# A change to a kernel

A Trainium2 kernel in Tile for eight cores. Each change is traced through the code before it is run; then its result is given, and at the end why.

## The inputs

From the reference program:

~~~python
D_MODEL = 2048
BATCH = 1
SEQ = 1024
DEPTH = 1
CHUNK = 64
EPS = 1e-6
D_A = D_MODEL // 2
A_HEADS = 8
A_DK = D_A // A_HEADS
A_DV = D_A // A_HEADS
D_B = D_MODEL // 2
CONV_W = 3
N_BRANCH = 2
IN_SIZES = (D_A, D_A, D_A, D_A, D_B, D_B, D_B, D_B)
IN_COLS = sum(IN_SIZES)
kernel_name = "hgrn2_shortconv_gated_hybrid"
_drawn_inputs = setup_float32
def setup_float32(seed: int = 0) -> dict:
    key = jax.random.key(0)
    ks = jax.random.split(key, 16)
    f32 = jnp.float32
    nrm = lambda k, shape, scale: (jax.random.normal(k, shape, f32) * scale)
    return {
        "x": nrm(ks[0], (BATCH, SEQ, D_MODEL), 1.0),
        "c": nrm(ks[1], (BATCH, D_MODEL), 1.0),
        "w_ada": nrm(ks[2], (DEPTH, D_MODEL, 3 * D_MODEL), D_MODEL ** -0.5),
        "b_ada": nrm(ks[3], (DEPTH, 3 * D_MODEL), 0.02),
        "g_pre": 1.0 + nrm(ks[4], (DEPTH, D_MODEL), 0.02),
        "w_in": nrm(ks[5], (DEPTH, D_MODEL, IN_COLS), D_MODEL ** -0.5),
        "lb_logits": nrm(ks[6], (DEPTH + 1, D_A), 0.1),
        "g_head_a": 1.0 + nrm(ks[7], (DEPTH, A_DV), 0.02),
        "conv_w": nrm(ks[8], (DEPTH, CONV_W, D_B), CONV_W ** -0.5),
        "conv_b": nrm(ks[9], (DEPTH, D_B), 0.02),
        "w_up_a": nrm(ks[10], (DEPTH, D_A, D_MODEL), D_A ** -0.5),
        "w_up_b": nrm(ks[11], (DEPTH, D_B, D_MODEL), D_B ** -0.5),
        "w_merge": nrm(ks[12], (DEPTH, D_MODEL, N_BRANCH * D_MODEL), D_MODEL ** -0.5),
        "b_merge": nrm(ks[13], (DEPTH, N_BRANCH * D_MODEL), 0.02),
        "w_o": nrm(ks[14], (DEPTH, D_MODEL, D_MODEL), D_MODEL ** -0.5),
        "g_post": 1.0 + nrm(ks[15], (DEPTH, D_MODEL), 0.02),
    }
def setup_float32(seed=0):
    import zlib
    import numpy as np
    out = dict(_drawn_inputs(seed))
    spreads = {}
    factors = {'g_pre': 3.018,
     'lb_logits': 3.998,
     'g_head_a': 64.0,
     'conv_b': 37.842,
     'b_merge': 8.0,
     'g_post': 14.766}
    for name, (base, spread) in spreads.items():
        noise = np.random.default_rng([zlib.crc32(name.encode()), seed]).standard_normal(out[name].shape)
        drawn = base * np.exp(spread * noise) if base else spread * noise
        out[name] = __import__('jax').numpy.asarray(drawn.astype(out[name].dtype))
    for name, factor in factors.items():
        out[name] = (out[name] * factor).astype(out[name].dtype)
    return out
def setup_inputs():
    return {k: jnp.asarray(v).astype(jnp.bfloat16) for k, v in setup_float32(0).items()}
~~~

## The kernel

This version passes the check below.

~~~python
from concourse import mybir
import concourse.bass as bass
from concourse.libnrt import ArmIdentity, get_fabric
from concourse.masks import make_identity
BF = mybir.dt.bfloat16
F32 = mybir.dt.float32
U16 = mybir.dt.uint16
A = mybir.AluOpType
AF = mybir.ActivationFunctionType
G = [list(range(8))]
EPS = 1e-6
D = 2048
KT = 16
def input_shard_spec():
    ax = ("core_a", "core_b", "hbm")
    return {
        "w_up_a": (None, None, ax),
        "w_up_b": (None, None, ax),
        "g_head_a": (None, None),
    }
def kernel(tc, ins, outs):
    nc = tc.nc
    out = outs[0]
    x = ins["x"][0]
    w_ada = ins["w_ada"][0]
    w_in = ins["w_in"][0]
    w_merge = ins["w_merge"][0]
    w_o = ins["w_o"][0]
    pid = nc.sync.partition_id()
    with tc.sbuf_pool(name="sb", bufs=1) as sb, tc.sbuf_pool(name="wk", bufs=1) as wk, \
            tc.psum_pool(name="ps", bufs=1) as pp:
        def slot(i, shape, name, dt=BF):
            return sb.tile(shape, dt, name=name, tag=f"t{i}")
        def big(name, shape=None, dt=F32):
            return pp.tile(shape or [128, 512], dt, name=name, tag="big", bufs=4)
        def tr(name, shape, dt):
            return pp.tile(shape, dt, name=name, tag="tr", bufs=2)
        def sc(name, shape, dt=F32):
            return pp.tile(shape, dt, name=name, tag="sc", bufs=1)
        def ob(name, shape, dt=F32):
            return pp.tile(shape, dt, name=name, tag="ob", bufs=1)
        nosync = mybir.DependencyInfo(mybir.DependencyClass.NoSync, mybir.DependencyReason.DATA)
        sync = mybir.DependencyInfo(mybir.DependencyClass.Sync, mybir.DependencyReason.DATA)
        last = {}
        def keep(key, one):
            if key in last:
                tc.add_manual_dep(one.ins, last[key].ins.name, nosync, reason="issue order")
            last[key] = one
            return one
        def ld(out, in_):
            return keep("ld", nc.sync.dma_start(out=out, in_=in_))
        def ln_exp_tables():
            tc.add_manual_dep(nc.scalar.preload_act_table_set("natural_log_exp_and_others").ins, last["act"].ins.name, nosync,
                              reason="table order")
        def act(*a, **k):
            return keep("act", nc.scalar.activation(*a, **k))
        vec = sb.tile([16, 128], BF, name="vec")
        vecb = sb.tile([16, 128], BF, name="vecb")
        vecc = sb.tile([4, 128], BF, name="vecc")
        xr = [slot(12, [128, D], "xr0"), slot(13, [128, D], "xr1"), slot(14, [128, D], "xr2"), slot(18, [128, D], "xr3")]
        nc.scalar.dma_start(out=vec[:, :], in_=ins["c"][0].rearrange("(r p) -> r p", p=128))
        for i in range(2):
            ld(xr[i][:], x[128 * i:128 * i + 128, :])
        ld(vecb[:, :], ins["g_pre"][0].rearrange("(r p) -> r p", p=128))
        ld(xr[2][0:32, :], x[256:512, :][bass.ds(pid * 32, 32), :])
        ada = [slot(j, [128, 4, 512], f"ada{j}") for j in range(4)]
        ada_v = w_ada.rearrange("(k p) e -> p k e", p=128)
        ld(ada[0][:], ada_v[:, 0:4, bass.ds(pid * 512, 512)])
        ld(vecc[:, :], ins["b_ada"][0][bass.ds(pid * 512, 512)].rearrange("(r p) -> r p", p=128))
        for j in range(1, 4):
            ld(ada[j][:], ada_v[:, 4 * j:4 * j + 4, bass.ds(pid * 512, 512)])
        for q in range(2):
            ld(xr[3][32 * q:32 * q + 32, :], x[256 * (q + 2):256 * (q + 3), :][bass.ds(pid * 32, 32), :])
        wm = [slot(8 + j, [128, 4, 2, 256], f"wm{j}") for j in range(4)]
        wm_v = w_merge.rearrange("(k p) (b e) -> p k b e", p=128, b=2)
        def after(load, event):
            tc.add_manual_dep(load.ins, event.ins.name, sync, reason="the exchange takes the DMA engines first")
            return load
        def load_wm(j, b):
            return ld(wm[j][:, :, b, :], wm_v[:, 4 * j:4 * j + 4, b, bass.ds(pid * 256, 256)])
        for j in range(2):
            load_wm(j, 0)
        vec2 = sb.tile([11, 128], BF, name="vec2")
        ld(vec2[0:2, :], ins["lb_logits"][:, bass.ds(pid * 128, 128)])
        ld(vec2[2:3, :], ins["g_head_a"][:, :])
        ld(vec2[3:6, :], ins["conv_w"][0][:, bass.ds(pid * 128, 128)])
        ld(vec2[6:7, :], ins["conv_b"][:, bass.ds(pid * 128, 128)])
        bm_src = ins["b_merge"][0].rearrange("(b c) -> b c", b=2)
        for b in range(2):
            ld(vec2[7 + 2 * b:9 + 2 * b, :], bm_src[b][bass.ds(pid * 256, 256)].rearrange("(r p) -> r p", p=128))
        ident = sb.tile([128, 128], BF, name="ident")
        make_identity(nc, ident[:])
        ones = sb.tile([128, 128], BF, name="ones")
        nc.gpsimd.memset(ones[:], 1.0)
        onef = wk.tile([128, 128], F32, name="onef", tag="b")
        nc.gpsimd.memset(onef[:], 1.0)
        eps = sb.tile([128, 1], F32, name="eps")
        nc.vector.memset(eps[:], EPS)
        def dv(one):
            return keep("dve", one)
        vps = sc("vps", [128, 16], BF)
        nc.tensor.transpose(vps[:], vec[:], ident[0:16, 0:16])
        Vc = sb.tile([128, 16], F32, name="Vc")
        dv(nc.vector.tensor_copy(Vc[:], vps[:]))
        ct_ = sb.tile([128, 16], F32, name="ct_")
        act(ct_[:], Vc[:], AF.Tanh, scale=0.5)
        ln_exp_tables()
        c2 = sb.tile([128, 16], F32, name="c2")
        dv(nc.vector.scalar_tensor_tensor(c2[:], ct_[:], 1.0, Vc[:], A.add, A.mult))
        cs = sb.tile([128, 16, 2], BF, name="cs")
        dv(nc.vector.tensor_scalar(cs[:, :, 0], c2[:], 0.5, None, A.mult))
        dv(nc.vector.scalar_tensor_tensor(cs[:, :, 1], c2[:], 0.5, cs[:, :, 0], A.mult, A.subtract))
        xT = [big(f"xT{j}", [128, 4, 256], BF) for j in range(4)]
        for i in range(2):
            for k in range(KT):
                nc.tensor.transpose(xT[k // 4][:, k % 4, 128 * i:128 * i + 128], xr[i][:, 128 * k:128 * k + 128], ident[:])
        dg = wk.tile([128, 4, 128], F32, name="dg", tag="lf")
        rps = sc("rps", [128, 352])
        Rt = wk.tile([128, 352], F32, name="Rt", tag="th")
        xR = sb.tile([128, KT, 256], F32, name="xR", tag="ys1")
        ss = [sb.tile([128, 1], F32, name=f"xss{i}") for i in range(4)]
        COL = [0, 128, 256, 288]
        ROWS = [128, 128, 32, 64]
        def sq(i):
            rows = ROWS[i]
            junk = slot(15 + i if i < 3 else 19, [128, D], f"junk{i}")
            if i != 1:
                act(junk[0:rows, :], xr[i][0:rows, :], AF.Square, accum_out=ss[i][0:rows, :])
            else:
                dv(nc.vector.scalar_tensor_tensor(junk[0:rows, :], xr[i][0:rows, :], 1.0, xr[i][0:rows, :],
                                                  A.mult, A.mult, accum_out=ss[i][0:rows, :]))
        def rstd(i):
            rows = ROWS[i]
            ln = sb.tile([128, 1], F32, name=f"xln{i}")
            act(ln[0:rows, :], ss[i][0:rows, :], AF.Ln, scale=1.0 / D, bias=eps[0:rows, :])
            rs = sb.tile([128, 1], F32, name=f"xrs{i}")
            act(rs[0:rows, :], ln[0:rows, :], AF.Exp, scale=-0.5)
            dv(nc.vector.tensor_scalar(dg[0:rows, i, 0:rows], ident[0:rows, 0:rows], rs[0:rows, 0:1], None, A.mult))
            return nc.tensor.matmul(rps[:, COL[i]:COL[i] + rows], onef[0:rows, :], dg[0:rows, i, 0:rows], start=True, stop=True,
                                    skip_group_check=True)
        xTo = [tr("xToA", [128, KT, 32], BF), tr("xToB", [128, KT, 64], BF)]
        xRo = [sb.tile([128, KT, 32], F32, name="xRoA", tag="ys0"), slot(15, [128, KT, 64], "xRoB", F32)]
        def own_t(i):
            rows = ROWS[2 + i]
            for k in range(KT):
                nc.tensor.transpose(xTo[i][:, k, :], xr[2 + i][0:rows, 128 * k:128 * k + 128], ident[0:rows, 0:rows])
        def own_r(i):
            lo, rows = COL[2 + i], ROWS[2 + i]
            dv(nc.vector.tensor_copy(Rt[:, lo:lo + rows], rps[:, lo:lo + rows]))
            dv(nc.vector.tensor_tensor(xRo[i][:], xTo[i][:], Rt[:, lo:lo + rows].unsqueeze(1).to_broadcast([128, KT, rows]),
                                       A.mult))
        sq(0)
        sq(1)
        rstd(0)
        rstd(1)
        dv(nc.vector.tensor_copy(Rt[:, 0:256], rps[:, 0:256]))
        own_t(0)
        sq(2)
        def xr_part(j):
            dv(nc.vector.tensor_tensor(xR[:, 4 * j:4 * j + 4, :], xT[j][:],
                                       Rt[:, 0:256].unsqueeze(1).to_broadcast([128, 4, 256]), A.mult))
        vpb = ob("vpb", [128, 16], BF)
        nc.tensor.transpose(vpb[:], vecb[:], ident[0:16, 0:16])
        V = sb.tile([128, 16], F32, name="V")
        dv(nc.vector.tensor_copy(V[:], vpb[:]))
        xr_part(0)
        xr_part(1)
        rstd(2)
        own_r(0)
        xr_part(2)
        xr_part(3)
        mps = ob("mps", [128, 4, 2])
        for k in range(KT):
            for c in range(4):
                nc.tensor.matmul(mps[:, c, :], ada[k // 4][:, k % 4, 128 * c:128 * c + 128], cs[:, k, :],
                                 start=(k == 0 and c == 0), stop=False, skip_group_check=True)
            if k == 0:
                for c in range(4):
                    nc.tensor.matmul(mps[:, c, 0:1], vecc[:], ident[0:4, c:c + 1], start=False, stop=False,
                                     skip_group_check=True)
        msb = sb.tile([128, 4, 2], F32, name="msb")
        keep("act", nc.scalar.copy(msb[:], mps[:]))
        mymod = sb.tile([128, 4], F32, name="mymod")
        mod_made = nc.gpsimd.tensor_tensor(mymod[:], msb[:, :, 0], msb[:, :, 1], A.add)
        mod = sb.tile([128, 8, 4], F32, name="mod")
        with tc.collective(replica_groups=G, shared_outs=[mod[:]], sems=1) as cc:
            (recv,) = cc.sems
            inc = cc.remote_dma_broadcast_einops(mod[:], mymod[:], remote_sem=recv, repeat="R p f -> S p R f")
            cc.wait_inc(recv, inc, acquire=[mod[:]])
        after(load_wm(2, 0), mod_made)
        load_wm(3, 0)
        for j in range(4):
            load_wm(j, 1)
        own_t(1)
        sq(3)
        modf = mod[:].rearrange("p r f -> p (r f)")
        gs = sb.tile([128, 16], F32, name="gs")
        dv(nc.vector.scalar_tensor_tensor(gs[:], modf[:, 16:32], 1.0, V[:], A.add, A.mult))
        hT = [sb.tile([128, 8, KT, 32], BF, name=f"hT{q}", tag=f"H{q}") for q in range(4)]
        h0v = hT[0][:].rearrange("p a b c -> p (a b c)").rearrange("p (k t) -> p k t", t=256)
        for k in range(KT):
            if k % 8 not in (1, 4, 6):
                dv(nc.vector.tensor_scalar(h0v[:, k, :], xR[:, k, :], gs[:, k:k + 1], modf[:, k:k + 1], A.mult, A.add))
            else:
                act(h0v[:, k, :], xR[:, k, :], AF.Identity, scale=gs[:, k:k + 1], bias=modf[:, k:k + 1])
        hown = sb.tile([128, 3, KT, 32], BF, name="hown", tag="xres")
        ht = sb.tile([128, KT, 32], F32, name="ht", tag="kz")
        nc.gpsimd.tensor_tensor(ht[:], xRo[0][:], gs[:].unsqueeze(2).to_broadcast([128, KT, 32]), A.mult)
        h_made = nc.gpsimd.tensor_tensor(hown[:, 0], ht[:], modf[:, 0:16].unsqueeze(2).to_broadcast([128, KT, 32]), A.add)
        rstd(3)
        own_r(1)
        for k in range(KT):
            act(hown[:, 1:3, k, :], xRo[1][:, k, :].rearrange("p (q t) -> p q t", q=2), AF.Identity,
                scale=gs[:, k:k + 1], bias=modf[:, k:k + 1])
        for qs in ((1,), (2, 3)):
            with tc.collective(replica_groups=G, shared_outs=[hT[q][:] for q in qs], sems=1) as cc:
                (recv,) = cc.sems
                inc = 0
                for q in qs:
                    inc += cc.remote_dma_broadcast_einops(hT[q][:], hown[:, q - 1], remote_sem=recv,
                                                          repeat="R p k t -> S p R k t")
                cc.wait_inc(recv, inc, acquire=[hT[q][:] for q in qs])
        def hk(q, k):
            return h0v[:, k, :] if q == 0 else hT[q][:, :, k, :]
        pm = sb.tile([128, 128], F32, name="pm")
        nc.gpsimd.memset(pm[:], 0.0)
        for s in (-96, -64, -32, 0, 32, 64, 96):
            nc.gpsimd.affine_select(out=pm[:], in_=pm[:], compare_op=A.not_equal, fill=1.0, base=s,
                                    pattern=[[-1, 128]], channel_multiplier=1)
        cmask = sb.tile([128, 4, 128], BF, name="cmask")
        nc.gpsimd.memset(cmask[:], 1.0)
        nc.gpsimd.affine_select(out=cmask[:], in_=cmask[:], compare_op=A.is_ge, fill=0.0, base=0,
                                pattern=[[0, 4], [1, 128]], channel_multiplier=-1)
        nc.gpsimd.memset(cmask[0:64, :, 64:128], 0.0)
        smask = sb.tile([128, 512], BF, name="smask")
        nc.gpsimd.memset(smask[:], 1.0)
        nc.gpsimd.memset(smask[:].rearrange("p (c t) -> p c t", t=64)[:, :, 0:1], 0.0)
        at = sb.tile([128, 4, 128], BF, name="at")
        kz = sb.tile([128, 4, 2, 128], BF, name="kz", tag="kz")
        nc.gpsimd.memset(at[:], 0.0)
        nc.gpsimd.memset(kz[:], 0.0)
        u = sb.tile([128, 2 + 1024], BF, name="u")
        nc.gpsimd.memset(u[:, 0:2], 0.0)
        SEG = [1, 2, 5, 6, 0, 3, 4, 7]
        w_in_v = w_in.rearrange("(k p) e -> p k e", p=128)
        win = {}
        def load_win(n):
            s = SEG[n]
            win[s] = slot((n + 4) % 8, [128, KT, 128], f"win{s}")
            return ld(win[s][:], w_in_v[:, :, bass.ds(pid * 128 + s * 1024, 128)])
        after(load_win(0), h_made)
        for n in range(1, 8):
            load_win(n)
        wg = [slot(18 + j, [128, 8, 256], f"wg{j}") for j in range(2)]
        for j in range(2):
            ld(wg[j][:], ada_v[:, 8 * j:8 * j + 8, bass.ds(pid * 256 + 4096, 256)])
        wu = [slot(12, [128, 8, 256], "wua"), slot(13, [128, 8, 256], "wub")]
        for b, nm in enumerate(("w_up_a", "w_up_b")):
            ld(wu[b][:], ins[nm][0].rearrange("(k p) e -> p k e", p=128))
        bg = sb.tile([128, 256], BF, name="bg")
        ld(bg[:], ins["b_ada"][:, bass.ds(pid * 256 + 4096, 256)].to_broadcast([128, 256]))
        gpo = sb.tile([128, 256], BF, name="gpo")
        ld(gpo[:], ins["g_post"][:, bass.ds(pid * 256, 256)].to_broadcast([128, 256]))
        xres = sb.tile([128, 4, 512], BF, name="xres", tag="xres")
        xq = x.rearrange("(q r) c -> r q c", q=4)
        for g in range(4):
            ld(xres[32 * g:32 * g + 32, :, :], xq[bass.ds(pid * 32, 32), :, 512 * g:512 * g + 512])
        wo_slots = [14, 16, 17, 19, 15, 18, 4, 5, 6, 7, 0, 1, 2, 3, 8, 9]
        wo = []
        def load_wo(lo, hi):
            for k in range(lo, hi):
                t = slot(wo_slots[k], [128, D], f"wo{k}")
                ld(t[:], w_o[128 * k:128 * k + 128, :])
                wo.append(t)
        ys = [sb.tile([128, 8, 2, 512], BF, name=f"ys{h}", tag=f"ys{h}") for h in range(2)]
        Sst = [sb.tile([128, 128], F32, name=f"S{i}") for i in range(2)]
        def proj(h, s, name):
            ps = big(f"{name}{h}")
            for qq in range(2):
                for k in range(KT):
                    nc.tensor.matmul(ps[:, 256 * qq:256 * qq + 256], win[s][:, k, :], hk(2 * h + qq, k),
                                     start=(k == 0), stop=(k == KT - 1))
            return ps
        def w5(name, dt=F32, tag=None):
            return wk.tile([128, 512], dt, name=name, tag=tag or name)
        def c3(ap):
            return ap.rearrange("p (c t) -> p c t", t=64)
        def merge(h):
            ps = {(b, c): big(f"mps{b}{c}") for b in range(2) for c in range(2)}
            for qq in range(2):
                for b in range(2):
                    for k in range(KT):
                        for c in range(2):
                            nc.tensor.matmul(ps[b, c][:, 256 * qq:256 * qq + 256], wm[k // 4][:, k % 4, b, 128 * c:128 * c + 128],
                                             hk(2 * h + qq, k), start=(k == 0), stop=(k == KT - 1))
                    if qq == 1:
                        for c in range(2):
                            t = wk.tile([128, 512], BF, name=f"mg{h}{b}{c}")
                            yield t, ps[b, c], b, c
        mg = {}
        def merge_tanh(h, t, ps, b, c):
            act(t[:], ps[:], AF.Tanh, scale=0.5, bias=bmh[:, 2 * b + c:2 * b + c + 1])
            mg[h, b, c] = t
        def half(h):
            fps = proj(h, 1, "f")
            th = w5("th")
            act(th[:], fps[:], AF.Tanh, scale=0.5)
            ln_exp_tables()
            ips = proj(h, 2, "i")
            lf = w5("lf")
            act(lf[:], th[:], AF.Ln, scale=h1[:, 0:1], bias=h2[:, 0:1])
            iT = w5("iT", BF)
            nc.scalar.copy(iT[:], ips[:])
            b = w5("b")
            nc.vector.tensor_tensor_scan(b[:], smask[:], lf[:], 0.0, A.mult, A.add)
            kk = w5("kk")
            nc.vector.tensor_scalar(kk[:], th[:], nh1[:, 0:1], h1[:, 0:1], A.mult, A.add)
            bm = w5("bm")
            nc.vector.tensor_tensor(c3(bm[:]), c3(b[:]), c3(b[:])[:, :, 31:32].to_broadcast([128, 8, 64]), A.subtract)
            bl = w5("bl")
            nc.vector.tensor_tensor(c3(bl[:]), c3(b[:])[:, :, 63:64].to_broadcast([128, 8, 64]), c3(b[:]), A.subtract)
            E4 = bl
            act(E4[:], bl[:], AF.Exp)
            E2 = w5("E2", tag="lf")
            act(E2[:], bm[:], AF.Exp, scale=-1.0)
            E1 = bm
            act(E1[:], bm[:], AF.Exp)
            E3 = b
            act(E3[:], b[:], AF.Exp)
            ko = w5("ko", BF)
            nc.vector.tensor_tensor(ko[:], kk[:], E4[:], A.mult)
            kr = w5("kr", BF)
            nc.vector.tensor_tensor(kr[:], kk[:], E2[:], A.mult)
            cps = proj(h, 5, "cc")
            cc_ = w5("cc_", tag="cv")
            nc.scalar.copy(cc_[:], cps[:])
            vt = tr("vt", [128, 4, 128], BF)
            for p in range(4):
                nc.tensor.transpose(vt[:, p, :], iT[:, 128 * p:128 * p + 128], ident[:])
            v = wk.tile([128, 4, 128], BF, name="v")
            nc.vector.tensor_copy(v[:], vt[:])
            vbp = proj(h, 6, "vb")
            o0 = 2 + 512 * h
            nc.vector.tensor_tensor(u[:, o0:o0 + 512], vbp[:], cc_[:], A.mult)
            kt_ = tr("kt_", [128, 4, 128], BF)
            for p in range(4):
                nc.tensor.transpose(kt_[:, p, :], ko[:, 128 * p:128 * p + 128], ident[:])
            nc.vector.tensor_copy(kz[0:64, :, 0, :], kt_[0:64])
            nc.vector.tensor_copy(kz[64:128, :, 1, :], kt_[64:128])
            cv = w5("cv")
            nc.scalar.activation(cv[:], u[:, o0:o0 + 512], AF.Identity, scale=cw[:, 2:3], bias=cw[:, 3:4])
            cv1 = cv
            nc.vector.scalar_tensor_tensor(cv1[:], u[:, o0 - 1:o0 + 511], cw[:, 1:2], cv[:], A.mult, A.add)
            cv2 = cv
            nc.vector.scalar_tensor_tensor(cv2[:], u[:, o0 - 2:o0 + 510], cw[:, 0:1], cv1[:], A.mult, A.add)
            qps = proj(h, 0, "q")
            qr = w5("qr", BF)
            nc.vector.tensor_tensor(qr[:], qps[:], E1[:], A.mult)
            qi = w5("qi", BF)
            nc.vector.tensor_tensor(qi[:], qps[:], E3[:], A.mult)
            Sb = wk.tile([128, 8, 128], BF, name="Sb")
            if h == 0:
                nc.vector.memset(Sst[0][:], 0.0)
            for g2 in range(2):
                ds = tr(f"ds{g2}", [128, 4, 128], F32)
                for c in range(4):
                    p = 2 * g2 + c // 2
                    nc.tensor.matmul(ds[:, c, :], kz[:, p, c % 2, :], v[:, p, :], start=True, stop=True)
                for c in range(4):
                    n = 4 * g2 + c
                    cur, nxt = Sst[n % 2], Sst[(n + 1) % 2]
                    if not (h == 0 and n == 0):
                        nc.scalar.copy(Sb[:, n, :], cur[:])
                    nc.vector.scalar_tensor_tensor(nxt[:], cur[:], E3[:, 64 * n + 63:64 * n + 64], ds[:, c, :], A.mult, A.add)
            zps = proj(h, 3, "z")
            tz = w5("tz")
            act(tz[:], zps[:], AF.Tanh, scale=0.5)
            zs = tz
            nc.vector.scalar_tensor_tensor(zs[:], tz[:], 1.0, zps[:], A.add, A.mult)
            scp = sc("scp", [128, 4, 128])
            for p in range(4):
                nc.tensor.matmul(scp[:, p, :], kr[:, 128 * p:128 * p + 128], qr[:, 128 * p:128 * p + 128], start=True, stop=True)
            nc.vector.copy_predicated(at[:], cmask[:].bitcast(U16), scp[:])
            bps = proj(h, 4, "bb")
            cb = cv2
            nc.vector.tensor_tensor(cb[:], bps[:], cv2[:], A.mult)
            op = ob("op", [128, 512])
            for p in range(4):
                first = h == 0 and p == 0
                nc.tensor.matmul(op[:, 128 * p:128 * p + 128], v[:, p, :], at[:, p, :], start=True, stop=False,
                                 skip_group_check=True)
                for e in range(2):
                    n = 2 * p + e
                    if first and e == 0:
                        continue
                    nc.tensor.matmul(op[:, 64 * n:64 * n + 64], Sb[:, n, :], qi[:, 64 * n:64 * n + 64], start=False,
                                     stop=True, skip_group_check=True)
            o2 = w5("o2", BF, tag="iT")
            nc.scalar.activation(o2[:], op[:], AF.Square)
            zbp = proj(h, 7, "zb")
            y = wk.tile([128, 2, 512], BF, name="y")
            tzb = w5("tzb")
            act(tzb[:], zbp[:], AF.Tanh, scale=0.5)
            ssp = sc("ssp", [128, 512])
            nc.tensor.matmul(ssp[:], ones[:], o2[:], start=True, stop=True)
            ln_exp_tables()
            ln = w5("rs")
            act(ln[:], ssp[:], AF.Ln, scale=1.0 / 128, bias=eps[:, 0:1])
            zbs = tzb
            nc.vector.scalar_tensor_tensor(zbs[:], tzb[:], 1.0, zbp[:], A.add, A.mult)
            rs = ln
            act(rs[:], ln[:], AF.Exp, scale=-0.5)
            nc.vector.tensor_tensor(y[:, 1, :], cb[:], zbs[:], A.mult)
            on = rs
            nc.vector.scalar_tensor_tensor(on[:], op[:], gh[:, 0:1], rs[:], A.mult, A.mult)
            nc.vector.tensor_tensor(y[:, 0, :], on[:], zs[:], A.mult)
            with tc.collective(replica_groups=G, shared_outs=[ys[h][:]], sems=1) as cc:
                (recv,) = cc.sems
                inc = cc.remote_dma_broadcast_einops(ys[h][:], y[:], remote_sem=recv, repeat="R p b t -> S p R b t")
                cc.wait_inc(recv, inc, acquire=[ys[h][:]])
        held = list(merge(0))
        vps2 = sc("vps2", [128, 11], BF)
        nc.tensor.transpose(vps2[:], vec2[:], ident[0:11, 0:11])
        V2 = sb.tile([128, 11], F32, name="V2")
        dv(nc.vector.tensor_copy(V2[:], vps2[:]))
        lbd = sb.tile([128, 1], F32, name="lbd")
        dv(nc.vector.tensor_tensor(lbd[:], V2[:, 0:1], V2[:, 1:2], A.subtract))
        lbt = sb.tile([128, 1], F32, name="lbt")
        bmh = sb.tile([128, 4], F32, name="bmh")
        dv(nc.vector.tensor_scalar(bmh[:], V2[:, 7:11], 0.5, None, A.mult))
        for one in held:
            merge_tanh(0, *one)
        act(lbt[:], lbd[:], AF.Tanh, scale=0.5)
        h1 = sb.tile([128, 1], F32, name="h1")
        dv(nc.vector.tensor_scalar(h1[:], lbt[:], -0.25, 0.25, A.mult, A.add))
        nh1 = sb.tile([128, 1], F32, name="nh1")
        dv(nc.vector.tensor_scalar(nh1[:], lbt[:], 0.25, -0.25, A.mult, A.add))
        h2 = sb.tile([128, 1], F32, name="h2")
        dv(nc.vector.tensor_scalar(h2[:], lbt[:], 0.25, 0.75, A.mult, A.add))
        gh = sb.tile([128, 1], F32, name="gh")
        dv(nc.vector.tensor_scalar(gh[:], V2[:, 2:3], 0.5, None, A.mult))
        cw = sb.tile([128, 4], F32, name="cw")
        dv(nc.vector.tensor_scalar(cw[:], V2[:, 3:7], 0.5, None, A.mult))
        half(0)
        csb = wk.tile([128, KT, 32], BF, name="csb", tag="qr")
        nc.vector.tensor_copy(csb[:], cs[:, :, 0:1].to_broadcast([128, KT, 32]))
        gps = big("gps", [128, 256])
        for k in range(KT):
            g = k % 4
            nc.tensor.matmul(gps[32 * g:32 * g + 32, :], csb[:, k, :], wg[k // 8][:, k % 8, :], start=(k < 4), stop=(k >= 12),
                             tile_position=(0, 32 * g))
        gsum = wk.tile([128, 256], F32, name="gsum", tag="kk")
        nc.scalar.copy(gsum[:], gps[:])
        gpt = big("gpt", [128, 256])
        nc.tensor.matmul(gpt[:], pm[:], gsum[:], start=True, stop=True)
        ga = wk.tile([128, 256], F32, name="ga", tag="tz")
        nc.vector.tensor_tensor(ga[:], gpt[:], bg[:], A.add)
        gb = wk.tile([128, 256], BF, name="gb", tag="tzb")
        nc.vector.scalar_tensor_tensor(gb[:], ga[:], 0.5, gpo[:], A.mult, A.mult)
        gall = slot(18, [128, 8, 256], "gall")
        with tc.collective(replica_groups=G, shared_outs=[gall[:]], sems=1) as cc:
            (recv,) = cc.sems
            inc = cc.remote_dma_broadcast_einops(gall[:], gb[:], remote_sem=recv, repeat="R p f -> S p R f")
            cc.wait_inc(recv, inc, acquire=[gall[:]])
        gp = sb.tile([128, 512], BF, name="gp")
        gallf = gall[:].rearrange("p r f -> p (r f)")
        for g in range(4):
            nc.vector.tensor_copy(gp[32 * g:32 * g + 32, :], gallf[32 * g:32 * g + 32, 512 * g:512 * g + 512])
        load_wo(0, 6)
        half(1)
        load_wo(6, 14)
        for one in merge(1):
            merge_tanh(1, *one)
        load_wo(14, 16)
        rr = [sb.tile([128, 8, 2, 32], BF, name=f"rr{q}") for q in range(4)]
        for h in range(2):
            for qq in range(2):
                q = 2 * h + qq
                mt = wk.tile([128, 8, 2, 32], BF, name="mt", tag=("qr", "qi", "y", "Sb")[q])
                for c in range(2):
                    part = []
                    for b in range(2):
                        ps = big("ups", [128, 256])
                        for k in range(8):
                            nc.tensor.matmul(ps[:], wu[b][:, k, 128 * c:128 * c + 128], ys[h][:, k, b, 256 * qq:256 * qq + 256],
                                             start=(k == 0), stop=(k == 7))
                        t = wk.tile([128, 256], F32, name=f"pp{b}", tag=("kk", "bl")[b])
                        nc.vector.scalar_tensor_tensor(t[:], mg[h, b, c][:, 256 * qq:256 * qq + 256], 1.0, ps[:], A.add, A.mult)
                        part.append(t)
                    nc.vector.tensor_tensor(mt[:, :, c, :], part[0][:].rearrange("p (s t) -> p s t", t=32),
                                            part[1][:].rearrange("p (s t) -> p s t", t=32), A.add)
                with tc.collective(replica_groups=G, shared_outs=[rr[q][:]], sems=1) as cc:
                    (recv,) = cc.sems
                    inc = cc.remote_dma_broadcast_einops(rr[q][:], mt[:], remote_sem=recv, rearrange="R p S c t -> S p R c t")
                    cc.wait_inc(recv, inc, acquire=[rr[q][:]])
        ln_exp_tables()
        place = {ArmIdentity(k, n=128).logical: ArmIdentity(k, n=128).pa for k in range(128)}
        fabric = get_fabric()
        def to_first(cc, recv, rv, q):
            for arm in tc.SwitchCoreId([mybir.EngineType.Pool, mybir.EngineType.SP], n=128):
                rank = arm.logical % 8
                first = place[arm.logical - rank]
                def mask(pa_):
                    return fabric.get_dma_mask(pa_.rid, int(pa_.se_id), first.rid, int(first.se_id))
                if rank == 0 and q == 0:
                    cc.wait_entry_barrier(synchronizes=[])
                if rank != 0:
                    cc.remote_dma(rv[:, rank, :], rv[:, 0, :], remote_sem=recv, pid=first.pnc, routing_id=first.rid,
                                  dma_engine_mask=mask(arm.pa))
                if rank == 0:
                    cc.wait_inc(recv, sum(bin(mask(place[arm.logical + r])).count("1") for r in range(1, 8)),
                                acquire=[rv[:, 1:8, :]])
                    for g in range(4):
                        nc.sync.dma_start(
                            out=out[0, 256 * q:256 * q + 256, 512 * g:512 * g + 512].rearrange("(r t) c -> t r c", t=32),
                            in_=rv[32 * g:32 * g + 32, :, :])
        def wproj(q, ps, lo, hi):
            for k in range(lo, hi):
                for g in range(4):
                    one = nc.tensor.matmul(ps[32 * g:32 * g + 32, :], rr[q][:, k // 2, k % 2, :],
                                           wo[k][:, 512 * g:512 * g + 512],
                                           start=(k == 0), stop=(k == KT - 1), tile_position=(0, 32 * g))
            return one
        def finish(q, ps, behind):
            jk = w5("jk", BF, tag="iT")
            ss = wk.tile([128, 1], F32, name="oss")
            nc.scalar.activation(jk[:], ps[:], AF.Square, accum_out=ss[:])
            pg = w5("pg", tag=("th", "lf")[q % 2])
            nc.vector.tensor_tensor(pg[:], ps[:], gp[:], A.mult)
            tot = sc("tot", [128, 1])
            mm = nc.tensor.matmul(tot[:], pm[:], ss[:], start=True, stop=True)
            if behind is not None:
                tc.add_manual_dep(mm.ins, behind.ins.name, nosync, reason="issue order")
            ln = wk.tile([128, 1], F32, name="oln")
            act(ln[:], tot[:], AF.Ln, scale=0.25 / D, bias=eps[:, 0:1])
            rs = wk.tile([128, 1], F32, name="ors")
            act(rs[:], ln[:], AF.Exp, scale=-0.5)
            nc.vector.scalar_tensor_tensor(rvs[q][:, 0, :], pg[:], rs[:, 0:1], xres[:, q, :], A.mult, A.add)
            to_first(cc, cc.sems[q], rvs[q], q)
        rvs = [sb.tile([128, 8, 512], BF, name=f"rv{q}", tag=f"H{q}") for q in range(4)]
        with tc.collective(replica_groups=G, shared_outs=[rv[:] for rv in rvs], sems=4) as cc:
            held = None
            for q in range(4):
                ps = big("wps")
                one = wproj(q, ps, 0, 6)
                if held is not None:
                    finish(q - 1, held, one)
                wproj(q, ps, 6, KT)
                held = ps
            finish(3, held, None)
~~~

## The check

Each version is built for the chip and then run in the instruction-level simulator with its race detector on. The run must end, and the outputs must be finite and agree with the reference within bounds. A version can fail by a data race, a semaphore race, a deadlock, NaN or inf, wrong values, a read of memory that it has not written, or a refusal by the build. The simulator fills memory that was never written with NaN and refuses most reads of bytes that still belong to an earlier tile. Tile gives a tile its slot at its first write; tiles of one tag take their slots in the order in which the code first writes them, while other ready work may be reordered; a deadlock over slots is found when the kernel is built. The race detector takes semaphore waits and drains, with what follows from them, as order. Queue order serves between TensorE's matmuls and transposes, except in the row-tile case below; on another engine it does not order a compute instruction's write after an earlier compute instruction's read, whatever the distance. It also counts as data races, when nothing orders them, two engines on one PSUM bank and 32-partition quadrant, reads included; two matmuls from different row tiles of one tiling mode into one bank and quadrant; and two Pool instructions in which different Q7 cores both read or both write the same 16 partitions, the cores being counted from each operand's start partition. A wait on an engine's compute instruction covers its earlier compute instructions. Most reads of SBUF or PSUM bytes last written under another tensor's name are refused, padding included.

## Change 1, to the kernel above

~~~diff
--- before.py
+++ after.py
@@ -54,6 +54,7 @@
                               reason="table order")
         def act(*a, **k):
             return keep("act", nc.scalar.activation(*a, **k))
+        last["act"] = nc.scalar.preload_act_table_set("natural_log_exp_and_others")
         vec = sb.tile([16, 128], BF, name="vec")
         vecb = sb.tile([16, 128], BF, name="vecb")
         vecc = sb.tile([4, 128], BF, name="vecc")
@@ -102,14 +103,17 @@
         nc.tensor.transpose(vps[:], vec[:], ident[0:16, 0:16])
         Vc = sb.tile([128, 16], F32, name="Vc")
         dv(nc.vector.tensor_copy(Vc[:], vps[:]))
-        ct_ = sb.tile([128, 16], F32, name="ct_")
-        act(ct_[:], Vc[:], AF.Tanh, scale=0.5)
-        ln_exp_tables()
+        ce = sb.tile([128, 16], F32, name="ce")
+        act(ce[:], Vc[:], AF.Exp, scale=-1.0)
+        cd = sb.tile([128, 16], F32, name="cd")
+        dv(nc.vector.tensor_scalar(cd[:], ce[:], 1.0, None, A.add))
+        cr = sb.tile([128, 16], F32, name="cr")
+        dv(nc.vector.reciprocal(cr[:], cd[:]))
+        cs = sb.tile([128, 16, 2], BF, name="cs")
+        dv(nc.vector.tensor_tensor(cs[:, :, 0], cr[:], Vc[:], A.mult))
         c2 = sb.tile([128, 16], F32, name="c2")
-        dv(nc.vector.scalar_tensor_tensor(c2[:], ct_[:], 1.0, Vc[:], A.add, A.mult))
-        cs = sb.tile([128, 16, 2], BF, name="cs")
-        dv(nc.vector.tensor_scalar(cs[:, :, 0], c2[:], 0.5, None, A.mult))
-        dv(nc.vector.scalar_tensor_tensor(cs[:, :, 1], c2[:], 0.5, cs[:, :, 0], A.mult, A.subtract))
+        dv(nc.vector.tensor_tensor(c2[:], cr[:], Vc[:], A.mult))
+        dv(nc.vector.tensor_tensor(cs[:, :, 1], c2[:], cs[:, :, 0], A.subtract))
         xT = [big(f"xT{j}", [128, 4, 256], BF) for j in range(4)]
         for i in range(2):
             for k in range(KT):
@@ -183,16 +187,18 @@
         mymod = sb.tile([128, 4], F32, name="mymod")
         mod_made = nc.gpsimd.tensor_tensor(mymod[:], msb[:, :, 0], msb[:, :, 1], A.add)
         mod = sb.tile([128, 8, 4], F32, name="mod")
-        with tc.collective(replica_groups=G, shared_outs=[mod[:]], sems=1) as cc:
-            (recv,) = cc.sems
-            inc = cc.remote_dma_broadcast_einops(mod[:], mymod[:], remote_sem=recv, repeat="R p f -> S p R f")
-            cc.wait_inc(recv, inc, acquire=[mod[:]])
+        with tc.collective(replica_groups=G, shared_outs=[mod[:]], sems=2) as mc:
+            recv, sent = mc.sems
+            inc = mc.remote_dma_broadcast_einops(mod[:], mymod[:], remote_sem=recv, repeat="R p f -> S p R f", local_sem=sent)
+            mc.wait_inc(recv, inc, acquire=[mod[:]])
         after(load_wm(2, 0), mod_made)
         load_wm(3, 0)
         for j in range(4):
             load_wm(j, 1)
-        own_t(1)
         sq(3)
+        warm = tr("warm", [128, 512], F32)
+        for _ in range(12):
+            nc.tensor.matmul(warm[:], ident[:], ada[3][:, 3, :], start=True, stop=True)
         modf = mod[:].rearrange("p r f -> p (r f)")
         gs = sb.tile([128, 16], F32, name="gs")
         dv(nc.vector.scalar_tensor_tensor(gs[:], modf[:, 16:32], 1.0, V[:], A.add, A.mult))
@@ -207,12 +213,15 @@
         ht = sb.tile([128, KT, 32], F32, name="ht", tag="kz")
         nc.gpsimd.tensor_tensor(ht[:], xRo[0][:], gs[:].unsqueeze(2).to_broadcast([128, KT, 32]), A.mult)
         h_made = nc.gpsimd.tensor_tensor(hown[:, 0], ht[:], modf[:, 0:16].unsqueeze(2).to_broadcast([128, KT, 32]), A.add)
-        rstd(3)
-        own_r(1)
-        for k in range(KT):
-            act(hown[:, 1:3, k, :], xRo[1][:, k, :].rearrange("p (q t) -> p q t", q=2), AF.Identity,
-                scale=gs[:, k:k + 1], bias=modf[:, k:k + 1])
-        for qs in ((1,), (2, 3)):
+        mc.wait_inc(sent, nc.gpsimd.remote_dma_broadcast_local_sem_inc, acquire_for_writing=[mymod[:]], block_collective=True)
+        def later():
+            own_t(1)
+            rstd(3)
+            own_r(1)
+            for k in range(KT):
+                act(hown[:, 1:3, k, :], xRo[1][:, k, :].rearrange("p (q t) -> p q t", q=2), AF.Identity,
+                    scale=gs[:, k:k + 1], bias=modf[:, k:k + 1])
+        def send_h(qs):
             with tc.collective(replica_groups=G, shared_outs=[hT[q][:] for q in qs], sems=1) as cc:
                 (recv,) = cc.sems
                 inc = 0
@@ -220,6 +229,7 @@
                     inc += cc.remote_dma_broadcast_einops(hT[q][:], hown[:, q - 1], remote_sem=recv,
                                                           repeat="R p k t -> S p R k t")
                 cc.wait_inc(recv, inc, acquire=[hT[q][:] for q in qs])
+        send_h((1,))
         def hk(q, k):
             return h0v[:, k, :] if q == 0 else hT[q][:, :, k, :]
         pm = sb.tile([128, 128], F32, name="pm")
@@ -285,7 +295,7 @@
             return wk.tile([128, 512], dt, name=name, tag=tag or name)
         def c3(ap):
             return ap.rearrange("p (c t) -> p c t", t=64)
-        def merge(h):
+        def merge(h, hook=None):
             ps = {(b, c): big(f"mps{b}{c}") for b in range(2) for c in range(2)}
             for qq in range(2):
                 for b in range(2):
@@ -293,6 +303,8 @@
                         for c in range(2):
                             nc.tensor.matmul(ps[b, c][:, 256 * qq:256 * qq + 256], wm[k // 4][:, k % 4, b, 128 * c:128 * c + 128],
                                              hk(2 * h + qq, k), start=(k == 0), stop=(k == KT - 1))
+                    if hook is not None and qq == 0 and b == 0:
+                        hook()
                     if qq == 1:
                         for c in range(2):
                             t = wk.tile([128, 512], BF, name=f"mg{h}{b}{c}")
@@ -301,12 +313,14 @@
         def merge_tanh(h, t, ps, b, c):
             act(t[:], ps[:], AF.Tanh, scale=0.5, bias=bmh[:, 2 * b + c:2 * b + c + 1])
             mg[h, b, c] = t
-        def half(h):
+        def half(h, hook=None):
             fps = proj(h, 1, "f")
             th = w5("th")
             act(th[:], fps[:], AF.Tanh, scale=0.5)
             ln_exp_tables()
             ips = proj(h, 2, "i")
+            if hook is not None:
+                hook()
             lf = w5("lf")
             act(lf[:], th[:], AF.Ln, scale=h1[:, 0:1], bias=h2[:, 0:1])
             iT = w5("iT", BF)
@@ -418,7 +432,8 @@
                 (recv,) = cc.sems
                 inc = cc.remote_dma_broadcast_einops(ys[h][:], y[:], remote_sem=recv, repeat="R p b t -> S p R b t")
                 cc.wait_inc(recv, inc, acquire=[ys[h][:]])
-        held = list(merge(0))
+        held = list(merge(0, later))
+        send_h((2, 3))
         vps2 = sc("vps2", [128, 11], BF)
         nc.tensor.transpose(vps2[:], vec2[:], ident[0:11, 0:11])
         V2 = sb.tile([128, 11], F32, name="V2")
@@ -451,24 +466,25 @@
                              tile_position=(0, 32 * g))
         gsum = wk.tile([128, 256], F32, name="gsum", tag="kk")
         nc.scalar.copy(gsum[:], gps[:])
-        gpt = big("gpt", [128, 256])
-        nc.tensor.matmul(gpt[:], pm[:], gsum[:], start=True, stop=True)
-        ga = wk.tile([128, 256], F32, name="ga", tag="tz")
-        nc.vector.tensor_tensor(ga[:], gpt[:], bg[:], A.add)
-        gb = wk.tile([128, 256], BF, name="gb", tag="tzb")
-        nc.vector.scalar_tensor_tensor(gb[:], ga[:], 0.5, gpo[:], A.mult, A.mult)
-        gall = slot(18, [128, 8, 256], "gall")
-        with tc.collective(replica_groups=G, shared_outs=[gall[:]], sems=1) as cc:
-            (recv,) = cc.sems
-            inc = cc.remote_dma_broadcast_einops(gall[:], gb[:], remote_sem=recv, repeat="R p f -> S p R f")
-            cc.wait_inc(recv, inc, acquire=[gall[:]])
         gp = sb.tile([128, 512], BF, name="gp")
-        gallf = gall[:].rearrange("p r f -> p (r f)")
-        for g in range(4):
-            nc.vector.tensor_copy(gp[32 * g:32 * g + 32, :], gallf[32 * g:32 * g + 32, 512 * g:512 * g + 512])
-        load_wo(0, 6)
-        half(1)
-        load_wo(6, 14)
+        def gate2():
+            gpt = big("gpt", [128, 256])
+            nc.tensor.matmul(gpt[:], pm[:], gsum[:], start=True, stop=True)
+            ga = wk.tile([128, 256], F32, name="ga", tag="tz")
+            nc.vector.tensor_tensor(ga[:], gpt[:], bg[:], A.add)
+            gb = wk.tile([128, 256], BF, name="gb", tag="tzb")
+            nc.vector.scalar_tensor_tensor(gb[:], ga[:], 0.5, gpo[:], A.mult, A.mult)
+            gall = slot(18, [128, 8, 256], "gall")
+            with tc.collective(replica_groups=G, shared_outs=[gall[:]], sems=1) as cc:
+                (recv,) = cc.sems
+                inc = cc.remote_dma_broadcast_einops(gall[:], gb[:], remote_sem=recv, repeat="R p f -> S p R f")
+                cc.wait_inc(recv, inc, acquire=[gall[:]])
+            gallf = gall[:].rearrange("p r f -> p (r f)")
+            for g in range(4):
+                nc.vector.tensor_copy(gp[32 * g:32 * g + 32, :], gallf[32 * g:32 * g + 32, 512 * g:512 * g + 512])
+        load_wo(0, 5)
+        half(1, gate2)
+        load_wo(5, 14)
         for one in merge(1):
             merge_tanh(1, *one)
         load_wo(14, 16)
@@ -524,7 +540,7 @@
         def finish(q, ps, behind):
             jk = w5("jk", BF, tag="iT")
             ss = wk.tile([128, 1], F32, name="oss")
-            nc.scalar.activation(jk[:], ps[:], AF.Square, accum_out=ss[:])
+            act(jk[:], ps[:], AF.Square, accum_out=ss[:])
             pg = w5("pg", tag=("th", "lf")[q % 2])
             nc.vector.tensor_tensor(pg[:], ps[:], gp[:], A.mult)
             tot = sc("tot", [128, 1])
~~~

### Trace

1. The diff, in order.
- A `preload_act_table_set` is issued first and stored in `last["act"]`.
- silu(c) changes from Tanh to Exp, add, reciprocal, multiply: new tiles `ce`, `cd`, `cr` [128,16] F32; `ct_` goes; `c2` and `cs` keep shape.
- The mod exchange gets `sems=2`, with `local_sem=sent`; the object is now `mc`.
- `own_t(1)` moves away; a PSUM tile `warm` (tag "tr") takes 12 matmuls.
- `mc.wait_inc(sent, ...)` comes after `h_made`.
- `own_t(1)`, `rstd(3)`, `own_r(1)` and the `hown[:,1:3]` writes become `later()`, run inside `merge(0)`; the h exchange splits into `send_h((1,))` and `send_h((2, 3))`.
- The second part of the gate becomes `gate2()`, run in `half(1)` after `ips`; `wo5` moves behind `half(1)`.
- `finish` chains its Square through `act`.

2. Tables and silu. The first `act` finds `last["act"]` set to the preload, so `keep` has an instruction to point at. Exp, Ln, Square and Identity run until the first Tanh; the Trainium skill lists a set holding both exp and ln, with cheap functions as filler in every set. `ce = exp(-c)`, `cd = 1 + ce`, `cr = 1/cd`, so `cr*Vc` is c·sigmoid(c), equal to the removed 0.5·c·(1+tanh(c/2)). With c drawn at unit scale nothing overflows. `cs[:, :, 0]` is the bf16 rounding and `cs[:, :, 1]` is `c2 - cs[:, :, 0]`, the residual, as before. Each input is written one line above its read. All operands are SBUF at partition 0, legal on VectorE. Closed.

3. Space. The slots t0..t19 take 20·4096 = 81920 B, H 32768, ys 32768, xres 4096, kz 2048: 153600. Other `sb` tiles, old version, come to about 15052: vectors 1024, ident and ones 512, pm 512, three masks/at 3072, u 2052, bg and gpo 1024, S 1024, gp 1024, rr 4096, small ones about 712. `wk` holds ten 2048 B tags, five 1024 B ones, v 1024, Sb and y 4096, mg 8192, statistics 12: 38924. The sum is 207576 B against about 212992 B, before padding. Growth is two 64 B tiles. It fits.

4. PSUM. big 4, tr 2, sc 1, ob 1 make 8 banks, unchanged. Order of first writes in "tr" is now xToA, `warm`, xToB, then `vt`. `warm` [128,512] F32 is 2048 B. Can xToB get a bank? xToA is released by `own_r(0)`, which precedes; `warm` by its last matmul. Both predate `later()`. xToB is written fully (16·64 bf16 = 2048 B) before `own_r(1)` reads it. `warm` is written by TensorE only, in queue order from one full-array position; nothing reads it. Its operands `ident` and `ada[3][:, 3, :]` were written before, and `win` in t3 (n=7) comes later in code. Closed.

5. `rps` (tag "sc"). `rstd(3)` now writes columns 288..351 in the middle of `merge(0)`. The next "sc" tile, `vps2`, is written after `list(merge(0, later))`, so `rps` still owns the bank. Its start=True clears bits but not data, as the Trainium skill's PSUM page says; earlier columns have been copied. `dg` (tag lf), `Rt` (th) and `onef` (b) are last used in `later()`, before `lf`, `th` and `b` are written in `half(0)`. Closed.

6. Does the hook break an accumulation? It runs at qq=0, b=0 after all k, when columns 0:256 of `ps[0,0]` and `ps[0,1]` are complete. `later()` writes tr and sc banks only. The four merge tiles need the xT banks, freed by `xr_part(0..3)`. No group is broken.

7. Slot 18: `xr[3]`, then `wg[0]`. The load of `wg[0]` stands in code before `own_t(1)` now reads `xr[3]`. Can this become a cycle? The load must wait for the release of `xr[3]`, which covers all accessors. The "ld" chain holds everything after `wg[0]`: `wg[1]`, `wu`, `bg`, `gpo`, then the xres and `wo` loads. What does `own_t(1)` need? `xr[3]`, `ident` and a "tr" bank; ahead of it in code on TensorE stand the 32 matmuls of b=0 on `h0v` with `wm[j][:, :, 0, :]`, whose loads precede `load_win(0)`. `load_win(0)` waits on `h_made`, which needs `xRo[0]`, `gs` and `modf`, none from `later()`. No edge returns to `wg[0]`.

8. Tag xres: `hown`, then `xres`. The `xres` loads now precede, in code, the writes of `hown[:,1:3]` and the read in `send_h((2, 3))`. They wait for that send. The send needs `later()`: `xr[3]` (loaded long ago), `ss[3]` from `sq(3)`, `gs`. None needs `wg`, `wu`, xres or `wo`. The matmuls of `merge(0)` at qq=1 need hT[1], from `send_h((1,))`, which needs only `hown[:, 0]`. The SP queue is held at xres, but all `win` and `wm` loads are ahead. No cycle.

9. Data of the h sends. `send_h((1,))` reads `hown[:, 0]`, made by `h_made`; ACT writes `hown[:, 1:3]` later, other bytes. `send_h((2, 3))` reads q-1 = 1 and 2 after all 16 `act` writes. hT[2], hT[3] are read only by `half(1)` and `merge(1)`. Slot 15: junk0, xRoB (16·64·4 = 4096 B), then `wo4`; the order holds.

10. `sent`. The broadcast increments it on completion at the sender; the wait takes `remote_dma_broadcast_local_sem_inc`, for one broadcast, and only one was issued. `recv` keeps its own count. No other increment meets `sent` in the printed lines. `mymod` is never rewritten, so a late local wait exposes no overwrite. The call falls after the `with` has ended; what the builder does with an `mc` used there is not printed, so no fault can be drawn from it. `block_collective=True` and the place before `send_h((1,))` fit a deferred local completion.

11. `gate2`. In `half(1)`: fps, ips, then `gpt` in "big"; four buffers, and fps is freed by `th`. `gsum` (tag kk) is read in the hook before `kk` is written. `ga` (tz) and `gb` (tzb) are written after `half(0)` ends with those tags and before `half(1)` writes them. `gall` follows `wg[0]` in t18, whose reader is the gps matmuls; `wo5` in t18 is loaded after `half(1)`, so after the copies to `gp`. load_wo(0,5) takes 14, 16, 17, 19, 15, whose last readers all precede. `wo` is appended as 0..4, 5..13, 14..15, so indices hold. `gp` is complete, 4·32 partitions, before `finish`.

12. `finish`: Square through `act` adds a no-sync edge in program order on ACT: Square, Ln, Exp per q, each after its data. The Square of q=1 follows the Exp of q=0, which depends on `tot` and the pm matmul placed behind wproj(1, 0..6); none of those need q=1's Square. Closed.

13. Nothing found fails. The riskiest new access is the late read of `xr[3]` and `hown` past the next tiles of their tags; it closes because `own_t(1)` and `send_h((2, 3))` need only loads ahead of `wg[0]`. The remaining doubt is `mc.wait_inc` after the block. The forecast is a pass.

Verdict before the run: it passes the check (chance of passing: 76 in 100).

### Result

The version passed the check.

## Why change 1 passed

A near version deadlocked:

~~~text
concourse.bass_interp.DeadlockException: Deadlock detected!
Tile gall_1166 (needed by I-1167, InstRemoteDMABroadcastHostgenTriggerAnt from kernel.py::478) is waiting for a slot of tag 't18' of pool 'sb' (bufs=1); all of that tag's slots are held by wo5_1089.
Tile tzb_1472 (needed by I-1473, InstActivation from kernel.py::56) is waiting for a slot of tag 'tzb' (without tag= or offset=, a tile's tag is its name) of pool 'wk' (bufs=1); all of that tag's slots are held by gb_1164.
Tile wo14_1644 (needed by I-1645, InstDMACopy from kernel.py::51) is waiting for a slot of tag 't8' of pool 'sb' (bufs=1); all of that tag's slots are held by wm0_129.
[cut]
~~~

From that version to this one:

~~~diff
--- before.py
+++ after.py
@@ -483,7 +483,7 @@
             for g in range(4):
                 nc.vector.tensor_copy(gp[32 * g:32 * g + 32, :], gallf[32 * g:32 * g + 32, 512 * g:512 * g + 512])
-        load_wo(0, 6)
+        load_wo(0, 5)
         half(1, gate2)
-        load_wo(6, 14)
+        load_wo(5, 14)
         for one in merge(1):
             merge_tanh(1, *one)
~~~

The fragile place is slot t18, which holds `xr[3]`, `wg[0]`, `gall` and, through `wo_slots[5] = 18`, `wo5`. Moving the gate's second part into `gate2()` puts the first write of `gall` inside `half(1, gate2)`.

The check states the deciding rule: tiles of one tag are first written in code order. Tile releases a slot only after all accessors of its tile. In the near version `load_wo(0, 6)` loads `wo5` ahead of `gall`. The message says so: `gall_1166` waits for t18, "held by wo5_1089". `wo5` is freed only after the `wproj` matmuls of all four q, and the last two need `rr[2]` and `rr[3]`, made from `ys[1]`, the product of `half(1)`. That half needs `tzb_1472`, whose slot is held by `gb_1164`, the source of the broadcast that comes behind I-1167, which waits for `gall`. This is the circle. The `wo14` wait on `wm0_129` is likely downstream, through `merge(1)`.

`load_wo(0, 5)` keeps it right: it uses slots 14, 16, 17, 19 and 15, and `wo5` comes with `load_wo(5, 14)`, after `gallf` was copied into `gp`. In the kernel before the change `load_wo(0, 6)` was safe because it stood after those copies. The build found the near deadlock, so no program reached a chip.

The trace in hindsight. The forecast was right. Step 11 decided it: `wo5` in t18 "is loaded after `half(1)`, so after the copies to `gp`", with slots and indices correct. Step 2 is false in "Each input is written one line above its read": `cr` is written four lines above the `c2` line that reads it; the conclusion stands. The totals in step 3 recount to 207576 B. Step 10 left open the use of `mc` after its block; the pass settles that the builder accepts it, and `block_collective=True` makes that call a Pool wait. Step 13 names the late reads of `xr[3]` and `hown` as riskiest; the near run shows t18's order of `gall` and `wo5` was the tighter spot.

To carry over. When a block that first writes a tile is moved into a later hook, list the tiles sharing its tag and check that no prefetch now written before the hook takes the slot while its readers depend, through data or through another slot, on the moved block's completion.
